# A change to a kernel

A Trainium2 kernel in Tile. Each change is traced through the code before it is run; then its result is given, and at the end why.

## The inputs

From the reference program:

~~~python
D_MODEL = 2048
BATCH = 1
SEQ = 256
DEPTH = 1
DA_HEADS = 8
DA_HEAD_DIM = 64
DA_V_DIM = 2 * DA_HEAD_DIM
NSA_HEADS = 16
NSA_KV_GROUPS = 4
NSA_HEADS_PER_GROUP = NSA_HEADS // NSA_KV_GROUPS
NSA_HEAD_DIM = 64
CMP_BLOCK = 32
CMP_STRIDE = 16
CMP_HIDDEN = 256
SLC_BLOCK = 64
SLC_TOPK = 16
N_LOCAL_BLOCKS = 2
WINDOW = 512
Q_BLOCK = 128
REL_BUCKETS = 32
REL_MAX_DIST = 128
REL_HEADS = DA_HEADS + NSA_HEADS
PEER_HEADS = 8
PEER_NKEYS = 128
PEER_EXPERTS = PEER_NKEYS * PEER_NKEYS
PEER_KEY_DIM = 128
PEER_TOPK = 16
PEER_CHUNK = 128
DN_ALPHA = (2 * DEPTH) ** 0.25
DN_BETA = (8 * DEPTH) ** -0.25
LN_EPS = 1e-5
NEG = -1e30
FORCE_SCORE = 1e4
DA_QK_W = DA_HEADS * 2 * DA_HEAD_DIM
DA_V_W = DA_HEADS * DA_V_DIM
NSA_Q_W = NSA_HEADS * NSA_HEAD_DIM
NSA_KV_W = NSA_KV_GROUPS * NSA_HEAD_DIM
NSA_GATE_W = 3 * NSA_HEADS
IN_SIZES = (DA_QK_W, DA_QK_W, DA_V_W, NSA_Q_W, NSA_KV_W, NSA_KV_W, NSA_KV_W, NSA_KV_W, NSA_KV_W, NSA_KV_W, NSA_GATE_W, D_MODEL, D_MODEL)
~~~

The reference program's inputs, by name, type and shape:

~~~text
x: float32 [1, 256, 2048]
w_in: float32 [1, 2048, 9776]
da_lam_q: float32 [1, 2, 64]
da_lam_k: float32 [1, 2, 64]
da_subln_g: float32 [1, 128]
cmp_pe_k: float32 [1, 32, 64]
cmp_w1_k: float32 [1, 2048, 256]
cmp_w2_k: float32 [1, 256, 64]
cmp_pe_v: float32 [1, 32, 64]
cmp_w1_v: float32 [1, 2048, 256]
cmp_w2_v: float32 [1, 256, 64]
w_branch_da: float32 [1, 1024, 2048]
w_branch_nsa: float32 [1, 1024, 2048]
w_out: float32 [1, 2048, 2048]
ln1_g: float32 [1, 2048]
ln1_b: float32 [1, 2048]
peer_wq: float32 [1, 2048, 1024]
peer_subkey1: float32 [1, 128, 64]
peer_subkey2: float32 [1, 128, 64]
peer_u: float32 [1, 16384, 2048]
peer_v: float32 [1, 16384, 2048]
ln2_g: float32 [1, 2048]
ln2_b: float32 [1, 2048]
rel_bias: float32 [32, 24]
~~~

## The kernel

This version passes the check below. Parts that the changes do not touch are left out, as marked.

~~~python
import math
from contextlib import ExitStack
import numpy as np
import concourse.bass as bass
import concourse.tile as tile
from concourse import mybir
from concourse._compat import with_exitstack
F32 = mybir.dt.float32
F32R = mybir.dt.float32r
F16 = mybir.dt.float16
U32 = mybir.dt.uint32
I32 = mybir.dt.int32
AF = mybir.ActivationFunctionType
OP = mybir.AluOpType
AX = mybir.AxisListType
PSUM = bass.MemoryType.PSUM
DRAM = bass.MemoryType.DRAM
S = 256
D = 2048
KT = 16
HALF = 1024
ALPHA = 2.0 ** 0.25
EPS = 1e-5
BIG = 3.0e38
NEG = -1e30
NCB = 15
NCAND = 50
I2 = 128
GSCALE = 2.0 ** 14
GCOST = 1.2
WARM = 12
CHUNKS = (
    ("qd0", "T", 512), ("qd1", "T", 512), ("kd0", "T", 512), ("kd1", "T", 512),
    ("vd0", "N", 512), ("vd1", "N", 512), ("cc", "T", 512), ("kk", "T", 512),
# ... lines 35 to 38 left out
CAND_SEGS = ((0, 1, 16), (1, 1, 8), (2, 1, 5), (3, 1, 4), (4, 1, 3), (5, 3, 2), (8, 8, 1))
def dap(t, offset, ap):
    return bass.AP(tensor=t.tensor, offset=t.offset + offset, ap=ap)
class Stream:
    def __init__(self, nc, pool, nraw, nsplit):
        self.nc = nc
        self.pool = pool
        self.nraw = nraw
        self.nsplit = nsplit
        self.jobs = []
        self.raw = {}
        self.parts = {}
        self.loaded = 0
        self.split_to = 0
        self.pos = 0
        self.cap = None
        self.depth = 2
    def add(self, src, width, kind="split", dest=None):
        self.jobs.append((src, width, kind, dest))
    def load_to(self, n):
        while self.loaded < min(n, len(self.jobs)):
            src, width, _, _ = self.jobs[self.loaded]
            t = self.pool.tile([128, HALF], F32, name="raw", bufs=self.nraw)
            self.nc.sync.dma_start(t[:, :width], src)
            self.raw[self.loaded] = t
            self.loaded += 1
    def split_upto(self, n, sub=None):
        sub = sub or self.nc.vector
        while self.split_to < min(n, len(self.jobs), self.cap or n):
            i = self.split_to
            self.load_to(i + 1)
            _, width, kind, dest = self.jobs[i]
            raw = self.raw.pop(i)
            if kind == "split":
                his, los = [], []
                nb = 1 if width <= 512 else 2
                w = width // nb
                for b in range(nb):
                    hi = self.pool.tile([128, 512], F32R, name="hi", bufs=self.nsplit)
                    lo = self.pool.tile([128, 512], F32R, name="lo", bufs=self.nsplit)
                    r = raw[:, b * w:b * w + w]
                    self.nc.scalar.copy(hi[:, :w], r)
                    sub.tensor_tensor(lo[:, :w], r, hi[:, :w].bitcast(F32), op=OP.subtract)
                    his.append(hi[:, :w])
                    los.append(lo[:, :w])
                self.parts[i] = (his, los)
            elif kind == "dest":
                hv, lv = dest()
                self.nc.scalar.copy(hv, raw[:, :width])
                sub.tensor_tensor(lv, raw[:, :width], hv.bitcast(F32), op=OP.subtract)
                self.parts[i] = None
            else:
                self.parts[i] = (raw,)
            self.split_to += 1
    def take(self):
        i = self.pos
        self.pos += 1
        self.split_upto(i + 1)
        return self.parts.pop(i)
    def ahead(self):
        self.split_upto(self.pos + self.depth)
        self.load_to(self.split_to + self.nraw)
@with_exitstack
def block_kernel(ctx, tc, x, xT, w_in, rel_bias, onehot, lamq, lamk, subln_g, pe, w1, w2k, w2v, cmask,
                 wbda, wbnsa, wout, ln1_gT, ln1_bT, ln1_g, ln1_b, wq, subk, u, v, ln2_g, ln2_b, out):
    nc = tc.nc
    V, A, PE, GP = nc.vector, nc.scalar, nc.tensor, nc.gpsimd
    ctx.enter_context(tc.manual_schedule())
    const = ctx.enter_context(tc.tile_pool(name="const", bufs=1))
    stream = ctx.enter_context(tc.tile_pool(name="stream", bufs=3))
    dram = ctx.enter_context(tc.tile_pool(name="dram", bufs=1, space=DRAM))
    psctx = ExitStack()
    ps = psctx.enter_context(tc.tile_pool(name="ps", bufs=1, space=PSUM))
    W = Stream(nc, stream, 3, 6)
    deferred = []
    late = []
    slots = []
    state = {"c": 0.0}
    def flush(every=False):
        for q in (deferred, late) if every else (deferred,):
            for f in q:
                f()
            q.clear()
    def step(fn, credit=1.0):
        part = W.take()
        flush()
        now, late[:] = list(late), []
        state["c"] = min(state["c"] + credit, 2.0)
        post = None
        while credit and slots and state["c"] > 0 and post is None:
            cost, pre, post = slots.pop(0)
            state["c"] -= cost
            if pre:
                pre()
        for f in now:
            f()
        W.ahead()
        fn(*(part or ()))
        if post:
            post()
    def drain():
        flush(True)
        while slots:
            _, pre, post = slots.pop(0)
            if pre:
                pre()
            if post:
                post()
            flush()
    def bg(cost, pre, post=None):
        slots.append((cost, pre, post))
    def bank(name, bufs):
        return ps.tile([128, 512], F32, name=name, bufs=bufs)
    def mm(o, a, b, start, stop):
        PE.matmul(o, a, b, start=start, stop=stop, skip_group_check=True)
    def mm_T(bk, his, los, mh, ml, k0, klast):
        for a, (h, l) in enumerate(zip(his, los)):
            k = k0 + a
            for cb in range(4):
                o = bk[cb // 2][:, 256 * (cb % 2):256 * (cb % 2) + 256]
                cs = slice(128 * cb, 128 * cb + 128)
                mm(o, h[:, cs], mh[:, k, :], k == 0 and cb % 2 == 0, False)
                mm(o, h[:, cs], ml[:, k, :], False, False)
                mm(o, l[:, cs], mh[:, k, :], False, k == klast)
    def mm_N(bk, his, los, sh, sl, k0, tiles, kfirst=0, klast=15):
        for a, (h, l) in enumerate(zip(his, los)):
            k = k0 + a
            for t in tiles:
                ts = slice(128 * t, 128 * t + 128)
                mm(bk[t], sh[:, k, ts], h, k == kfirst, False)
                mm(bk[t], sh[:, k, ts], l, False, False)
                mm(bk[t], sl[:, k, ts], h, False, k == klast)
    def halves(pair):
        return [[t[:, 0:512], t[:, 512:1024]] for t in pair]
    def identity(pool):
        t = pool.tile([128, 128], F32, name="ident")
        GP.memset(t, 0.0)
        GP.affine_select(out=t, in_=t, compare_op=OP.not_equal, fill=1.0, base=0,
                         pattern=[[-1, 128]], channel_multiplier=1)
        return t
    eps = const.tile([128, 1], F32, name="eps")
    V.memset(eps, EPS)
    bias_d = dram.tile([24, 383], F32, name="bias_d")
    skew_d = dram.tile([24, 128, 383], F32, name="skew_d")
    h_d = dram.tile([128, 2, D], F32, name="h_d")
    act_d = dram.tile([I2 // 2, 128, 512], F32, name="act_d")
    pL = ExitStack()
    lp = pL.enter_context(tc.tile_pool(name="lp", bufs=1))
    ident = identity(lp)
    warm = bank("tp", 1)
    for _ in range(WARM):
        mm(warm[:, 0:128], ident, ident, True, True)
    pX = ExitStack()
    xp = pX.enter_context(tc.tile_pool(name="xp", bufs=1))
    pA = ExitStack()
    xhi = xp.tile([128, KT, S], F32R, name="xhi")
    xlo = xp.tile([128, KT, S], F32R, name="xlo")
    def x_job(k, n):
        W.add(dap(xT, k * S, [[KT * S, 128], [1, n * S]]), n * S, "dest",
              lambda: [t[:, k:k + n, :].rearrange("p a b -> p (a b)") for t in (xhi, xlo)])
        plan.append(("x", None, 0, 0, n // 4))
    plan = []
    off = 0
    for name, form, width in CHUNKS:
        for j in range(8):
            if off == 0:
                x_job(0, 2)
                for b in range(2):
                    W.add(dap(w_in, 512 * b, [[1024, 128], [1, 512]]), 512)
                    plan.append((name, form, width, 0, b))
                x_job(2, 2)
            else:
                if name == "qd0" and j % 2 == 0:
                    x_job(2 * j, 4)
                W.add(dap(w_in, off, [[2 * width, 128], [1, 2 * width]]), 2 * width)
                plan.append((name, form, width, j, 0))
            off += 256 * width
            if name == "qn1":
                W.add(dap(w1, j * 128 * 1024, [[1024, 128], [1, 1024]]), 1024, "raw")
                plan.append(("w1", None, j // 4, j % 4, 0))
    for n in range(4):
        for br, wt in ((0, wbda), (1, wbnsa)):
            for j in range(4):
                W.add(dap(wt, (n * 4 + j) * 128 * 1024, [[1024, 128], [1, 1024]]), 1024)
    hold = {}
    for n in range(4):
        for j in range(8):
            W.add(dap(wout, (n * 8 + j) * 128 * 1024, [[1024, 128], [1, 1024]]), 1024,
                  *(("dest", lambda j=j: hold[j]) if n == 3 and j < 6 else ()))
    for n in range(2):
        for j in range(8):
            W.add(dap(wq, (n * 8 + j) * 128 * 1024, [[1024, 128], [1, 1024]]), 1024,
                  *(("dest", lambda: hold["q"]) if n == 0 and j == 3 else ()))
    for i2 in range(I2):
        for j in range(2):
            W.add(dap(u, (2 * i2 + j) * 128 * 1024, [[1024, 128], [1, 1024]]), 1024)
    W.load_to(3)
    ap_ = pA.enter_context(tc.tile_pool(name="attn", bufs=1))
    early = lp.tile([128, 4096], F32, name="gd")
    relb = ap_.tile([64, 24], F32, name="relb")
    oneh = early[0:64, 0:383]
    GP.memset(relb, NEG)
    GP.dma_start(relb[0:32, :], rel_bias)
    GP.dma_start(oneh, onehot)
    brow = early[0:24, 384:767]
    def bias_mm():
        bps = bank("lg", 2)
        PE.matmul(bps[0:24, 0:383], relb, oneh, start=True, stop=True)
        deferred.append(lambda: V.tensor_copy(brow, bps[0:24, 0:383]))
    def bias_skew(k):
        if k == 0:
            nc.sync.dma_start(bias_d, brow)
        else:
            nc.sync.dma_start(skew_d[6 * k - 6:6 * k],
                              dap(bias_d, 383 * 6 * (k - 1), [[383, 6], [0, 128], [1, 383]]))
    for _ in range(12):
# ... lines 255 to 258 left out
        bg(4, lambda k=k: bias_skew(k))
    def bcast(dst, src, n):
        GP.dma_start(dst, dap(src, 0, [[0, 128], [1, n]]))
    lq = early[:, 768:896]
    lk = early[:, 896:1024]
    gsub = ap_.tile([128, 128], F32, name="gsub")
# ... lines 265 to 267 left out
    cm = ap_.tile([128, 2, 2, NCB], F32, name="cm")
    GP.dma_start(cm, cmask)
    pet = ap_.tile([128, 2, 16], F32, name="pet")
    GP.dma_start(pet, pe)
    w2ks = ap_.tile([128, 2, 128], F32, name="w2ks")
    w2vs = ap_.tile([128, 2, 64], F32, name="w2vs")
# ... lines 274 to 276 left out
    nlam = ap_.tile([128, 1], F32, name="nlam")
    lsum = ap_.tile([128, 2], F32, name="lsum")
    lam_init = 0.8 - 0.6 * math.exp(0.0)
    def lam():
        V.tensor_tensor(lq, lq, lk, op=OP.mult)
        V.tensor_reduce(out=lsum, in_=lq.rearrange("p (a b) -> p a b", a=2), op=OP.add, axis=AX.X)
        A.activation(lsum, lsum, AF.Exp)
        V.tensor_tensor(nlam, lsum[:, 1:2], lsum[:, 0:1], op=OP.subtract)
        V.tensor_scalar(nlam, nlam, -lam_init, None, op0=OP.add)
    bg(1, lam)
    qdT = ap_.tile([128, 8, S], F32, name="qdT")
    kdT = ap_.tile([128, 8, S], F32, name="kdT")
    qs = [ap_.tile([128, 8, S], F32R, name=f"qs{i}") for i in range(2)]
    vd = ap_.tile([128, 2, 1024], F32, name="vd")
    khi = ap_.tile([128, 4, 2, S], F32R, name="khi")
    klo = ap_.tile([128, 4, 2, S], F32R, name="klo")
    vm = ap_.tile([128, 2, 560], F32, name="vm")
    cT = early[:, 1024:2048].rearrange("p (a s) -> p a s", a=4)
    AT = [early[:, 2048 + 1024 * i:2048 + 1024 * i + 960].rearrange("p (a g c) -> p a g c", a=16, g=4)
          for i in range(2)]
    gt = {}
    hidK = ap_.tile([128, 2, 4, NCB], F32, name="hidK")
    hidV = ap_.tile([128, 2, 4, 4, 32], F32, name="hidV")
    kcT = ap_.tile([128, 4, 2, 16], F32, name="kcT")
    vcb = ap_.tile([128, 4, 256], F32, name="vcb")
    on = lp.tile([128, 2, D], F32, name="r1")
# ... lines 303 to 305 left out
    gsig = ap_.tile([128, 2, 48], F32, name="gsig")
# ... lines 307 to 309 left out
    def evac_T(name, acc, *bs):
        for b in bs:
# ... lines 312 to 327 left out
            elif name[0] == "g":
                nm = "gd" if name[1] < "4" else "gn"
                if nm not in gt:
                    gt[nm] = lp.tile([128, KT, S], F32, name=nm)
                k = 4 * (int(name[1]) % 4) + 2 * b
                A.copy(gt[nm][:, k:k + 2, :], src)
            elif name == "kk":
                for o in range(2):
                    here, there = slice(64 * o, 64 * o + 64), slice(64 - 64 * o, 128 - 64 * o)
                    A.copy(khi[here, o::2, b, :], src[here])
                    V.tensor_tensor(klo[here, o::2, b, :], src[here], khi[here, o::2, b, :].bitcast(F32),
                                    op=OP.subtract)
                    for kt in (khi, klo):
                        GP.tensor_copy(kt[there, o::2, b, :], kt[here, o::2, b, :])
            else:
                A.copy(cT[:, 2 * b:2 * b + 2, :], src)
        if name == "cc" and 1 in bs:
            for i, (kv, g) in enumerate([(kv, g) for kv in range(2) for g in range(4)]):
                slots.insert(i, (0.6, lambda kv=kv, g=g: build_AT(kv, g), None))
    def evac_N(name, width, acc):
        for t in range(2):
            dst = vd if name[1] == "d" else vm
            k = int(name[2]) * width
            A.copy(dst[:, t, k:k + width], acc[t][:, :width])
        if name == "vm1":
            A.activation(gsig, vm[:, :, 512:560], AF.Exp, scale=-1.0)
            V.tensor_scalar(gsig, gsig, 1.0, None, op0=OP.add)
            V.reciprocal(gsig, gsig)
    def build_AT(kv, g):
        src = cT[64 * (g % 2):64 * (g % 2) + 64, 2 * kv + g // 2, :]
        for jj in range(2):
            s = bass.AP(tensor=src.tensor, offset=src.offset + jj, ap=[list(src.ap[0]), [2, 16], [16, NCB]])
            V.tensor_tensor(AT[kv][64 * jj:64 * jj + 64, :, g, :], s,
                            pet[64 * jj:64 * jj + 64, kv, :, None].to_broadcast([64, 16, NCB]), op=OP.add)
    tbs = {}
    def load_tb(h):
        if h < 24 and h not in tbs:
            t = ap_.tile([128, S], F32, name="tb", bufs=4)
            GP.dma_start(t, dap(skew_d, h * 128 * 383 + 127, [[382, 128], [1, S]]))
            tbs[h] = t
    units = [("da", h) for h in range(8)] + [(br, h) for h in range(16) for br in ("slc", "win")]
    ust = {}
    def u_logits(un):
        kind, h = un
        st = ust.setdefault(un, {})
        if kind == "da":
            load_tb(h)
            load_tb(h + 1)
# ... lines 376 to 396 left out
    def u_softmax(un):
        kind, h = un
# ... lines 399 to 402 left out
        nm = ap_.tile([128, 4], F32, name="nm", bufs=3)
        sm = ap_.tile([128, 4], F32, name="sm", bufs=6)
        st["P"] = []
        for m, lg in enumerate(st["lg"]):
            P = ap_.tile([128, 384], F32, name="P", bufs=4)
# ... lines 408 to 414 left out
        rs = ap_.tile([128, 4], F32, name="rs", bufs=6)
        V.reciprocal(rs[:, 0:2 * n], sm[:, 0:2 * n])
        if kind == "da":
            c = ap_.tile([128, 2], F32, name="cda", bufs=3)
# ... lines 419 to 432 left out
    def u_trans(un):
        st = ust[un]
        tp = bank("tp", 1)
        P = st["P"][0]
        for b in range(3):
            PE.transpose(tp[:, 128 * b:128 * b + 128], P[:, 128 * b:128 * b + 128], ident)
        st["tp"] = tp
    def u_evac(un):
        st = ust[un]
        wt = ap_.tile([128, 384], F32, name="wt", bufs=3)
        if un[1] % 2 == 0:
            A.copy(wt, st["tp"][:, 0:384])
        else:
            V.tensor_copy(wt, st["tp"][:, 0:384])
        st["wt"] = wt
    def u_pv(un):
        kind, h = un
        st = ust[un]
        if kind == "da":
            n, vv, c0 = 128, vd, h * 128
        else:
            n, vv, c0 = 64, vm, (0 if kind == "slc" else 256) + (h // 4) * 64
        pv = bank("pv", 1)
        wt = st["wt"]
        mm(pv[:, n:2 * n], wt[:, 0:128], vv[:, 0, c0:c0 + n], True, False)
        mm(pv[:, n:2 * n], wt[:, 128:256], vv[:, 1, c0:c0 + n], False, True)
        mm(pv[:, 0:n], wt[:, 256:384], vv[:, 0, c0:c0 + n], True, True)
        st["pv"] = pv
    def u_out(un):
        kind, h = un
        st = ust.pop(un)
        rs, pv = st["rs"], st["pv"]
        for t in range(2):
            r = rs[:, 1 - t:2 - t]
            if kind == "da":
                V.tensor_scalar(o_sb[:, t, h * 128:h * 128 + 128], pv[:, t * 128:t * 128 + 128], r, None, op0=OP.mult)
            else:
                d = n_sb[:, t, h * 64:h * 64 + 64]
                V.scalar_tensor_tensor(d, pv[:, t * 64:t * 64 + 64], r, d, op0=OP.mult, op1=OP.add)
    def pipeline(us, pace):
        n = len(us)
        for k in range(n + 5):
            def pre(k=k):
                if 0 <= k - 1 < n:
                    u_softmax(us[k - 1])
                if 0 <= k - 3 < n:
                    u_evac(us[k - 3])
                if 0 <= k - 5 < n:
                    u_out(us[k - 5])
            def post(k=k):
                if 0 <= k < n:
                    u_logits(us[k])
                if 0 <= k - 2 < n:
                    u_trans(us[k - 2])
                if 0 <= k - 4 < n:
                    u_pv(us[k - 4])
            bg(pace, pre, post)
    def da_finish():
        st = {}
        def squares(t):
            if t == 0:
                st["sq"] = ap_.tile([128, 2, 1024], F32, name="vd")
                st["ss"] = ap_.tile([128, 2, 8], F32, name="ss")
            sq = st["sq"][:, t, :]
            V.tensor_tensor(sq, o_sb[:, t, :], o_sb[:, t, :], op=OP.mult)
            V.tensor_reduce(out=st["ss"][:, t, :], in_=sq.rearrange("p (h e) -> p h e", h=8), op=OP.add, axis=AX.X)
        def rms():
            ss = st["ss"]
            A.activation(ss, ss, AF.Sqrt, scale=1.0 / 128.0, bias=eps)
            V.reciprocal(ss, ss)
            V.tensor_scalar(ss, ss, 1.0 - lam_init, None, op0=OP.mult)
        def scale(t):
            ov = o_sb[:, t, :].rearrange("p (h e) -> p h e", h=8)
            V.tensor_tensor(ov, ov, st["ss"][:, t, :, None].to_broadcast([128, 8, 128]), op=OP.mult)
            V.tensor_tensor(ov, ov, gsub[:, None, :].to_broadcast([128, 8, 128]), op=OP.mult)
        bg(2, lambda: squares(0))
        bg(2, lambda: squares(1))
        bg(1, rms)
        bg(2, lambda: scale(0))
        bg(2, lambda: scale(1))
    def to_T(src, hi, lo):
        def part(b):
            tp = bank("tp", 1)
            for a in range(2):
                for t in range(2):
                    PE.transpose(tp[:, 256 * a + 128 * t:256 * a + 128 * t + 128],
                                 src[:, t, (2 * b + a) * 128:(2 * b + a) * 128 + 128], ident)
            def ev():
                tv = tp.rearrange("p (a s) -> p a s", a=2)
                A.copy(hi[:, 2 * b:2 * b + 2, :], tv)
                V.tensor_tensor(lo[:, 2 * b:2 * b + 2, :], tv, hi[:, 2 * b:2 * b + 2, :].bitcast(F32),
                                op=OP.subtract)
            deferred.append(ev)
        return part
    hps = {}
    def w1_step(kv, j, raw):
        if j == 0:
            hps[kv] = bank("acc", 4)
        wv = raw.rearrange("p (a n) -> p a n", a=4)
        for a in range(4):
            jt = 4 * j + a
            for b in range(2):
                mm(hps[kv][:, 64 * b:64 * b + 60], wv[:, a, 128 * b:128 * b + 128],
                   AT[kv][:, jt, :, :], jt == 0 and b == 0, jt == 15)
        if j == 3:
            late.append(lambda: w1_evac(kv))
    def w1_evac(kv):
        src = hps[kv][:, 0:128].rearrange("p (b n) -> p b n", b=2)[:, :, 0:60]
        if kv == 0:
            A.activation(hidK, src.rearrange("p b (g c) -> p b g c", g=4), AF.Gelu_apprx_tanh)
        else:
            hv = ap_.tile([128, 2, 60], F32, name="hv")
            A.activation(hv, src, AF.Gelu_apprx_tanh)
            for b in range(2):
                V.tensor_copy(hidV[:, b, :, :, 0:NCB],
                              hv[:, b, :].rearrange("p (g c) -> p g c", g=4)[:, :, None, :]
                              .to_broadcast([128, 4, 4, NCB]))
    def cmp_kv():
        p = bank("tp", 1)
        for b in range(2):
            mm(p[:, 0:60], w2ks[:, b, :], hidK[:, b, :, :], b == 0, b == 1)
        for g in range(4):
            for b in range(2):
                mm(p[:, 64 + 64 * g:128 + 64 * g], hidV[:, b, g, :, :], w2vs[:, b, :], False, b == 1)
        def ev():
            for o in range(2):
                here = slice(64 * o, 64 * o + 64)
                V.tensor_copy(kcT[here, :, o, 0:NCB], p[here, 0:60].rearrange("p (g c) -> p g c", g=4))
            for r in range(4):
                V.tensor_copy(vcb[32 * r:32 * r + 32, :, 64 * r:64 * r + 64],
                              p[32 * r:32 * r + 32, 64:320].rearrange("p (g d) -> p g d", g=4))
        deferred.append(ev)
    cst = {}
    def cmp_logits():
        lg = bank("lg", 2)
        for t in range(2):
            for hp in range(8):
                mm(lg[:, t * 256 + hp * 32:t * 256 + hp * 32 + 32],
                   qnT[:, hp // 4, hp % 4, t * 128:t * 128 + 128], kcT[:, hp // 2, :, :], True, True)
        cst["lg"] = lg.rearrange("p (t h c) -> p t h c", t=2, h=16)
    def cmp_softmax():
        Pc = ap_.tile([128, 2, 16, 32], F32, name="hidV")
        GP.memset(Pc, 0.0)
        mx = ap_.tile([128, 2, 16], F32, name="cmx")
# ... lines 577 to 586 left out
    def cmp_weights():
        Pc, mx = cst["P"], cst["r"]
        for t in range(2):
            p1 = Pc[:, t, :, 0:NCB]
            V.tensor_tensor(p1, p1, cm[:, t, 1, None, :].to_broadcast([128, 16, NCB]), op=OP.mult)
            V.tensor_reduce(out=mx[:, t, :], in_=p1, op=OP.add, axis=AX.X)
        V.tensor_scalar(mx, mx, 1e-30, None, op0=OP.max)
        V.reciprocal(mx, mx)
        for t in range(2):
            V.tensor_tensor(mx[:, t, :], mx[:, t, :],
                            gsig[:, t, :].rearrange("p (h b) -> p h b", b=3)[:, :, 0], op=OP.mult)
    def cmp_trans(t):
        tp = bank("tp", 1)
        for b in range(4):
            PE.transpose(tp[:, 128 * b:128 * b + 128],
                         cst["P"][:, t, 4 * b:4 * b + 4, :].rearrange("p a b -> p (a b)"), ident)
        def ev():
            cw = ap_.tile([128, 512], F32, name="cw")
            A.copy(cw, tp)
            cst["w"] = cw
        deferred.append(ev)
    def cmp_pv(t, b):
        pv = bank("pv", 1)
        for a in range(2):
            g = 2 * b + a
            mm(pv[:, 256 * a:256 * a + 256], cst["w"][:, 128 * g:128 * g + 128], vcb[:, g, :], True, True)
        def ev():
            V.tensor_tensor(n_sb[:, t, 512 * b:512 * b + 512].rearrange("p (h d) -> p h d", h=8),
                            pv.rearrange("p (h d) -> p h d", h=8),
                            cst["r"][:, t, 8 * b:8 * b + 8, None].to_broadcast([128, 8, 64]), op=OP.mult)
        deferred.append(ev)
    parts = {}
    def parts_of(nm, tags):
        parts[nm] = [ap_.tile([128, 8, S], F32R, name=tag) for tag in tags]
    acc = {}
    for name, form, width, j, half in plan:
        if name == "x":
            step(lambda: None, half)
            continue
        if name == "w1":
            step(lambda raw, kv=width, jj=j: w1_step(kv, jj, raw), 0)
            continue
        if name == "cc" and j == 1:
            pipeline(units[:8], 2.9)
            da_finish()
            bg(1, lambda: parts_of("a", ("qdT", "kdT")))
            for b in range(4):
                bg(1, None, lambda b=b: to_T(o_sb, *parts["a"])(b))
        if name == "g0" and j == 0:
            bg(1, None, cmp_kv)
            bg(1, None, cmp_logits)
# ... lines 638 to 647 left out
        if form == "T":
            def fn(hi, lo, j=j, half=half):
                if j == 0 and half == 0:
                    acc["b"] = [bank("acc", 4) for _ in range(2)]
                mm_T(acc["b"], hi, lo, xhi, xlo, 2 * j + half, 15)
            step(fn, 0.5 if name == "qd0" and j == 0 else 1)
            if j == 7:
                def ev(name=name, b=acc["b"]):
                    evac_T(name, b, 0)
                    late.append(lambda: evac_T(name, b, 1))
                late.append(ev)
        else:
            def fn(hi, lo, j=j, width=width):
                if j == 0:
                    acc["b"] = [bank("acc", 4) for _ in range(2)]
                mm_N([b[:, :width] for b in acc["b"]], hi, lo, xhi, xlo, 2 * j, (0, 1))
# ... lines 664 to 666 left out
    mhi = xp.tile([128, KT, S], F32R, name="xhi")
    mlo = xp.tile([128, KT, S], F32R, name="xlo")
    def gates(nm, n, b):
        return gt[nm][:, 4 * n + 2 * b:4 * n + 2 * b + 2, :]
    def sigmoids(nm, n):
        g = gt[nm][:, 4 * n:4 * n + 4, :]
        A.activation(g, g, AF.Sigmoid)
    def merge_a(n, bk):
        sigmoids("gd", n)
        for b in range(2):
            gd = gates("gd", n, b)
            V.tensor_tensor(gd, bk[b].rearrange("p (a s) -> p a s", a=2), gd, op=OP.mult)
    def merge_b(n, bk, b):
        gd, gn = gates("gd", n, b), gates("gn", n, b)
        V.tensor_tensor(gn, bk[b].rearrange("p (a s) -> p a s", a=2), gn, op=OP.mult)
        V.tensor_tensor(gd, gd, gn, op=OP.add)
    def merge_parts(n, b):
        k = 4 * n + 2 * b
        gd = gates("gd", n, b)
        A.copy(mhi[:, k:k + 2, :], gd)
        V.tensor_tensor(mlo[:, k:k + 2, :], gd, mhi[:, k:k + 2, :].bitcast(F32), op=OP.subtract)
    def merge(n, bk):
        bg(1, lambda: [sigmoids("gn", n), merge_b(n, bk, 0)])
        bg(1, lambda: [merge_b(n, bk, 1), merge_parts(n, 0)])
        bg(1, lambda: merge_parts(n, 1))
    for n in range(4):
        for br in range(2):
# ... lines 694 to 697 left out
            for j in range(4):
                def fn(hi, lo, j=j):
                    mm_T(bk, hi, lo, shi, slo, 2 * j, 7)
                step(fn)
# ... lines 702 to 707 left out
    r1 = lp.tile([128, 2, D], F32, name="r1")
    xt = lp.tile([128, 2, D], F32, name="gd")
# ... lines 710 to 713 left out
    st1 = const.tile([128, 2, 4, 6], F32, name="st")
    pH = ExitStack()
    hp = pH.enter_context(tc.tile_pool(name="hold", bufs=1))
    for j in range(2, 6):
        hold[j] = [hp.tile([128, HALF], F32R, name=f"h{x}{j}") for x in "hl"]
    hgn = lp.tile([128, 4, HALF], F32R, name="gn")
# ... lines 720 to 722 left out
    g1T = const.tile([128, KT], F32, name="g1T")
    b1T = const.tile([128, KT], F32, name="b1T")
    GP.dma_start(g1T, ln1_gT)
    GP.dma_start(b1T, ln1_bT)
    def residual(r, st, h, bk, t, n):
        d = r[:, t, n * 512:n * 512 + 512]
        V.scalar_tensor_tensor(d, h[:, t, n * 512:n * 512 + 512], ALPHA, bk, op0=OP.mult, op1=OP.add)
        V.bn_stats(out=st[:, t, n, :], in_=d)
    W.cap = W.pos + 33
    for n in range(4):
        bk = [bank("acc", 4) for _ in range(2)]
        def out_mm(j, hi, lo, ts_, bk=bk, **flags):
            mm_N(bk, hi, lo, mhi, mlo, 2 * j, ts_, **flags)
        for j in range(8):
            def fn(*parts, j=j):
                if n == 3:
                    hold[j] = parts or halves(hold[j])
                out_mm(j, *(parts or hold[j]), (0, 1) if n < 3 else (0,))
# ... lines 741 to 745 left out
    def stats(st, t):
        mv = const.tile([128, 2], F32, name="mv", bufs=2)
        rstd = const.tile([128, 1], F32, name="rstd", bufs=2)
        V.bn_aggr(out=mv, in_=st[:, t, :, :].rearrange("p a b -> p (a b)"))
        A.activation(rstd, mv[:, 1:2], AF.Sqrt, bias=eps)
        V.reciprocal(rstd, rstd)
        return mv, rstd
    def norm(t):
        residual(r1, st1, xt, bk[t], t, 3)
        mv, rstd = stats(st1, t)
        for n in range(4):
            d = r1[:, t, n * 512:n * 512 + 512]
            V.tensor_scalar(d, d, mv[:, 0:1], rstd, op0=OP.subtract, op1=OP.mult)
    norm(0)
    pY = ExitStack()
    yp = pY.enter_context(tc.tile_pool(name="yp", bufs=1, side="right"))
    yhi = yp.tile([128, KT, S], F32R, name="yhi")
    ylo = yp.tile([128, KT, S], F32R, name="ylo")
    def y_trans(t):
        tps = []
        for c in range(4):
            tp = bank(*(("lg", 2) if c < 2 else ("tp", 1) if c == 2 else ("pv", 1)))
            for a in range(4):
                PE.transpose(tp[:, 128 * a:128 * a + 128], r1[:, t, (4 * c + a) * 128:(4 * c + a) * 128 + 128], ident)
            tps.append(tp)
        return tps
    def y_parts(t, tps, sub_eng):
        def sub(c, yt):
            h, l = [y[:, 4 * c:4 * c + 4, 128 * t:128 * t + 128] for y in (yhi, ylo)]
            sub_eng.tensor_tensor(l, yt, h.bitcast(F32), op=OP.subtract)
        last = None
        for c, tp in enumerate(tps):
            yt = hp.tile([128, 4, 128], F32, name="yt", bufs=2)
# ... lines 779 to 790 left out
    def out_1(js):
        for j in js:
            out_mm(j, *hold[j], (1,), kfirst=12, klast=11)
    out_1((6, 7, 0, 1))
    W.cap, W.depth = None, 2
# ... lines 796 to 812 left out
    slotT = yp.tile([128, 4, S], F16, name="slotT")
    tk = pT.enter_context(tc.tile_pool(name="tk", bufs=1, side="right"))
    gb = lp.tile([128, 2, D], F32, name="gd")
    def rows_of(dst, src, q):
        c = slice(HALF * q, HALF * q + HALF)
        GP.dma_start(dst[:, c], dap(src, HALF * q, [[0, 128], [1, HALF]]))
    for i, src in enumerate((ln1_g, ln1_b)):
# ... lines 820 to 823 left out
    iota = tk.tile([128, 64], F32, name="iota")
    GP.iota(iota, pattern=[[1, 64]], base=0, channel_multiplier=0, allow_small_or_imprecise_dtypes=True)
    sk = tk.tile([128, 256], F32, name="sk")
# ... lines 827 to 829 left out
    sc = tk.tile([128, 2, 8, 256], F32, name="sc")
    vv = tk.tile([128, 2, 8, 2, 16], F32, name="vv")
    ix = tk.tile([128, 2, 8, 2, 16], U32, name="ix")
    ixf = tk.tile([128, 2, 8, 2, 16], F32, name="ixf")
    cand = tk.tile([128, 2, 8, NCAND], F32, name="cand")
    cid = tk.tile([128, 2, 8, NCAND], F32, name="cid")
    best = tk.tile([128, 2, 8, 16], F32, name="best")
    pos = tk.tile([128, 2, 8, 16], U32, name="pos")
    posf = tk.tile([128, 2, 8, 16], F32, name="posf")
    eid = tk.tile([128, 2, 8, 16], F32, name="eid")
    eidi = tk.tile([128, 2, 8, 16], I32, name="eidi")
    sel = tk.tile([128, 3, 2, 128], F32, name="sel")
    gsum = tk.tile([128, 2, 8], F32, name="gsum")
    qrow = tk.tile([128, 2, 512], F32, name="qrow")
    qts = {}
    def h_rows():
        for t in range(2):
            for n in range(4):
                c = slice(n * 512, n * 512 + 512)
                d = r1[:, t, c]
                GP.tensor_tensor(d, d, gb[:, 0, c], op=OP.mult)
                GP.tensor_tensor(d, d, gb[:, 1, c], op=OP.add)
            GP.dma_start(h_d[:, t, :], r1[:, t, :])
    def q_rows():
        qts[0] = tk.tile([128, 4, S], F32, name="qt", bufs=2)
        for t in range(2):
            A.copy(qrow[:, t, :], bkq[t])
    def q_trans(t):
        tp = bank("tp", 1)
        for a in range(4):
            PE.transpose(tp[:, 128 * a:128 * a + 128], qrow[:, t, 128 * a:128 * a + 128], ident_k)
        deferred.append(lambda: A.copy(qts[0][:, :, 128 * t:128 * t + 128], tp.rearrange("p (a s) -> p a s", a=4)))
    def q_evac(bk):
        qts[1] = tk.tile([128, 4, S], F32, name="qt", bufs=2)
        for b in range(2):
            A.copy(qts[1][:, 2 * b:2 * b + 2, :], bk[b].rearrange("p (a s) -> p a s", a=2))
    def scores(h):
        lg = bank("lg", 2)
        for t in range(2):
            mm(lg[:, 256 * t:256 * t + 256], qts[h // 4][:, h % 4, 128 * t:128 * t + 128], sk, True, True)
        deferred.append(lambda: A.copy(sc[:, :, h, :], lg.rearrange("p (t n) -> p t n", t=2)))
    def top16(items):
        for src, o, i in items:
            V.max(out=o[:, 0:8], in_=src)
        ws = []
        for src, o, i in items:
            V.max_index(out=i[:, 0:8], in_max=o[:, 0:8], in_values=src)
            w = tk.tile([128, 128], F32, name="wk", bufs=4)[:, 0:src.shape[-1]]
            V.match_replace(out=w, in_to_replace=o[:, 0:8], in_values=src, imm_value=-BIG)
            ws.append(w)
        for (src, o, i), w in zip(items, ws):
            V.max(out=o[:, 8:16], in_=w)
        for (src, o, i), w in zip(items, ws):
            V.max_index(out=i[:, 8:16], in_max=o[:, 8:16], in_values=w)
    def key_top(h, t):
        top16([(sc[:, t, h, 128 * b:128 * b + 128], vv[:, t, h, b, :], ix[:, t, h, b, :]) for b in range(2)])
# ... lines 886 to 888 left out
        for src, dst in ((vv, cand), (ixf, cid)):
# ... lines 890 to 902 left out
    def cand_top(t, h):
        top16([(cand[:, t, k, :], best[:, t, k, :], pos[:, t, k, :]) for k in (h, h + 1)])
    eqs = {}
    def pick(t, h):
        if h == 0:
            V.tensor_copy(posf[:, t], pos[:, t])
        eq = tk.tile([128, 16, NCAND], F32, name="eq", bufs=2)
# ... lines 910 to 931 left out
    def sel_T(t):
        tp = bank("tp", 1)
        for c in range(3):
            PE.transpose(tp[:, 128 * c:128 * c + 128], sel[:, c, t, :], ident_k)
        def ev():
            ts = slice(128 * t, 128 * t + 128)
            A.copy(slotT[:, 0:2, ts], tp[:, 0:256].rearrange("p (c s) -> p c s", c=2))
            A.activation(slotT[:, 2, ts], tp[:, 256:384], AF.Copy, scale=GSCALE)
            V.scalar_tensor_tensor(slotT[:, 3, ts], tp[:, 256:384], GSCALE, slotT[:, 2, ts],
                                   op0=OP.mult, op1=OP.subtract)
        deferred.append(ev)
# ... lines 943 to 945 left out
    HI = I2 // 2
    NP = I2 // 2
    def open_G(i):
        if i == 0:
            h_rows()
            pL.close()
        else:
            pT.close()
            gs["oh"] = pO.enter_context(tc.tile_pool(name="ohp", bufs=1, side="right"))
            gs["n0"] = len(stashed)
            keys = gs["keys"] = gs["oh"].tile([128, 128], F16, name="keys")
            GP.iota(keys, pattern=[[1, 128]], base=0, channel_multiplier=0, allow_small_or_imprecise_dtypes=True)
        gp = pG[i].enter_context(tc.tile_pool(name=f"gp{i}", bufs=1))
        gs["G", i] = gp.tile([128, HI, S], F32, name=f"G{i}")
# ... lines 960 to 978 left out
        bg(2.5, lambda t=t: cands(t))
# ... lines 980 to 983 left out
        bg(1.5, lambda t=t: gate(t))
        bg(0.5, None, lambda t=t: sel_T(t))
    def G_pair(p):
        q = p % (NP // 2)
        return gs["G", p // (NP // 2)][:, 2 * q:2 * q + 2, :].rearrange("p a s -> p (a s)")
    def g_onehot(q):
        oa = gs["oh"].tile([128, 4, 128], F16, name="oa", bufs=2)
        eq = gs["oh"].tile([128, 4, 128], F16, name="eq", bufs=1)
        ob = gs["oh"].tile([128, 2, 4, 128], F16, name="ob", bufs=2)
        key1, key2, ghi, glo = [slotT[:, c, 4 * q:4 * q + 4, None].to_broadcast([128, 4, 128]) for c in range(4)]
        keys = gs["keys"][:, None, :].to_broadcast([128, 4, 128])
        V.tensor_tensor(eq, keys, key2, op=OP.is_equal)
        GP.tensor_tensor(ob[:, 0], eq, ghi, op=OP.mult)
        GP.tensor_tensor(ob[:, 1], eq, glo, op=OP.mult)
        V.tensor_tensor(oa, keys, key1, op=OP.is_equal)
        gs[q] = (oa, ob)
    def g_mm(q):
        gps = bank("lg", 2)
        oa, ob = gs.pop(q)
        for k in range(4):
            for c in range(2):
                mm(gps[:, 128 * k:128 * k + 128], oa[:, k, :], ob[:, c, k, :], k == 0 and c == 0, c == 1)
        def ev():
            gv = gps.rearrange("p (t i) -> p i t", t=4)
            ts = slice(4 * q, 4 * q + 4)
            n0 = min(2 * gs["n0"], HI)
            g0, g1 = gs["G", 0], gs["G", 1]
            V.scalar_tensor_tensor(g0[:, 0:n0, ts], gv[:, 0:n0, :], 1.0 / GSCALE, g0[:, 0:n0, ts],
                                   op0=OP.mult, op1=OP.mult)
            if n0 < HI:
                A.activation(g0[:, n0:HI, ts], gv[:, n0:HI, :], AF.Copy, scale=1.0 / GSCALE)
            A.activation(g1[:, :, ts], gv[:, HI:I2, :], AF.Copy, scale=1.0 / GSCALE)
            if q == 63:
                gs["done"] = True
                pO.close()
# ... lines 1019 to 1021 left out
        bg(GCOST, lambda q=q: g_onehot(q) if q < 64 else None, lambda q=q: g_mm(q - 1) if q else None)
    stashed, spilled = [], []
    for p in range(NP):
        bk = bank("acc", 4)
        for b in range(2):
            for j in range(2):
                def fn(hi, lo, b=b, j=j):
                    o = bk[:, 256 * b:256 * b + 256]
                    for a in range(8):
                        k = 8 * j + a
                        h, l = [x[a // 4][:, 128 * (a % 4):128 * (a % 4) + 128] for x in (hi, lo)]
                        mm(o, h, yhi[:, k, :], k == 0 and b == 0, False)
                        mm(o, h, ylo[:, k, :], False, False)
                        mm(o, l, yhi[:, k, :], False, k == 15)
                step(fn)
        def ev(p=p, bk=bk):
            if ("G", 1) not in gs and p < NP // 2:
                A.activation(G_pair(p), bk, AF.Gelu_apprx_tanh)
                stashed.append(p)
                return
            act = yp.tile([128, 512], F32, name="act", bufs=1)
            A.activation(act, bk, AF.Gelu_apprx_tanh)
            if gs["done"]:
                V.tensor_tensor(G_pair(p), act, G_pair(p), op=OP.mult)
            else:
                A.dma_start(act_d[p], act)
                spilled.append(p)
# ... lines 1049 to 1052 left out
    held = [(NP - 2, 0), (NP - 2, 1), (NP - 1, 0), (NP - 1, 1)]
# ... lines 1054 to 1059 left out
    w0 = pG[2].enter_context(tc.tile_pool(name="w0", bufs=1))
    back = {}
    wsp = {}
    def reload(n):
        if n < NP and vorder[n] in spilled:
            t = wp.tile([128, 512], F32, name="back", bufs=3)
            GP.dma_start(t, act_d[vorder[n]])
            back[n] = t
    def wsplit(n):
        if n >= NP:
            return
        g = G_pair(vorder[n])
        if n in back:
            V.tensor_tensor(g, back.pop(n), g, op=OP.mult)
        pool, bufs = (wp, 3) if n else (w0, 1)
        whi = pool.tile([128, 512], F32R, name="whi", bufs=bufs)
        wlo = pool.tile([128, 512], F32R, name="wlo", bufs=bufs)
        A.copy(whi, g)
        V.tensor_tensor(wlo, g, whi.bitcast(F32), op=OP.subtract)
        wsp[n] = (whi, wlo)
# ... lines 1080 to 1084 left out
    vps = ctx.enter_context(tc.tile_pool(name="vps", bufs=1, space=PSUM, reuse_waits="tile"))
    wp = ctx.enter_context(tc.tile_pool(name="wp", bufs=1, side="right"))
    acc = [[vps.tile([128, 512], F32, name=f"o{t}{c}") for c in range(4)] for t in range(2)]
    second_half = [n for n in range(NP) if vorder[n] >= NP // 2]
    st2 = const.tile([128, 2, 4, 6], F32, name="st")
    fin = {}
    def open_tail():
        pG[1].close()
        fp = ctx.enter_context(tc.tile_pool(name="fp", bufs=1))
        fin["h"] = fp.tile([128, 2, D], F32, name="hb")
        fin["g"] = fp.tile([128, 2, D], F32, name="g2")
# ... lines 1096 to 1099 left out
        for i, src in enumerate((ln2_g, ln2_b)):
            for q in range(2):
                pieces.append(lambda i=i, src=src, q=q: rows_of(fin["g"][:, i, :], src, q))
        for n, b in held[:3]:
            for j in range(2):
                last_hold[n, b, j] = [fp.tile([128, HALF], F32R, name=f"v{x}{n}{b}{j}") for x in "hl"]
    pieces = []
    def v_mm(n, b, j, hi, lo, ts_, cs=(0, 1)):
        whi, wlo = wsp[n]
        first = n == 0 and b == 0
        last = n == NP - 1 and b == 1
        for t in ts_:
            ws = slice(256 * b + 128 * t, 256 * b + 128 * t + 128)
            for w, m, f, l in ((whi, hi, first, False), (whi, lo, False, False), (wlo, hi, False, last)):
                for c in cs:
                    mm(acc[t][2 * j + c], w[:, ws], m[c], f, l)
    for n in range(3):
        reload(n)
    for n in range(NP):
# ... lines 1119 to 1129 left out
                def fn(*parts):
                    if (n, b) in held:
                        parts = last_hold[n, b, j] = parts or halves(last_hold[n, b, j])
                    v_mm(n, b, j, *parts, (0,) if (n, b) in held else (0, 1))
# ... lines 1134 to 1137 left out
        if n == NP - 12:
            A.activation(const.tile([128, 1], F32, name="rstd", bufs=2), eps, AF.Sqrt)
# ... lines 1140 to 1143 left out
    def chunk(t, n):
        return h2[:, t, n * 512:n * 512 + 512], slice(n * 512, n * 512 + 512)
    def store(t, n):
        d, c = chunk(t, n)
        nc.sync.dma_start(out[t, :, c], d)
    def by_pool(t, n, mv, rstd):
        if n == 0:
            nmr = fin["n", t] = const.tile([128, 1], F32, name="nmr", bufs=2)
            V.scalar_tensor_tensor(nmr, mv[:, 0:1], -1.0, rstd, op0=OP.mult, op1=OP.mult)
        d, c = chunk(t, n)
        A.activation(d, d, AF.Identity, scale=rstd, bias=fin["n", t])
        GP.tensor_tensor(d, d, g2[:, 0, c], op=OP.mult)
        GP.tensor_tensor(d, d, g2[:, 1, c], op=OP.add)
        store(t, n)
    def by_dve(t, n, mv, rstd):
        d, c = chunk(t, n)
        V.scalar_tensor_tensor(d, d, mv[:, 0:1], g2[:, 0, c], op0=OP.subtract, op1=OP.mult)
        V.scalar_tensor_tensor(d, d, rstd, g2[:, 1, c], op0=OP.mult, op1=OP.add)
        store(t, n)
# ... lines 1163 to 1176 left out
_SHAPE = (1, 256, 2048)
def _tiles(w, width):
    w = np.asarray(w)
    K, N = w.shape
    return w.reshape(K // 256, 2, 128, N // width, width).transpose(3, 0, 2, 1, 4).reshape(-1)
def _buckets():
    n = np.maximum(255 - np.arange(383), 0)
    nf = np.maximum(n, 1).astype(np.float32)
    large = 16 + (np.log(nf / np.float32(16)) / np.float32(math.log(8)) * np.float32(16)).astype(np.int32)
    b = np.where(n < 16, n, np.minimum(large, 31))
    e = np.zeros((64, 383), np.float32)
    valid = 255 - np.arange(383) >= 0
    e[b[valid], np.arange(383)[valid]] = 1.0
    e[32, ~valid] = 1.0
    return e
def _cmask():
    q = np.arange(256).reshape(2, 128)
    ok = (np.arange(NCB)[None, None, :] * 16 + 31) <= q[:, :, None]
    m = np.stack([np.where(ok, 0.0, NEG), ok.astype(np.float64)], axis=2)
    return np.ascontiguousarray(m.transpose(1, 0, 2, 3)).astype(np.float32)
# ... lines 1197 to 1208 left out
    w1 = np.stack([i["cmp_w1_k"][0], i["cmp_w1_v"][0]])
# ... lines 1210 to 1238 left out
_ARGS = ["x", "xT", "w_in", "rel_bias", "onehot", "lamq", "lamk", "subln_g", "pe", "w1", "w2k", "w2v", "cmask",
         "wbda", "wbnsa", "wout", "ln1_gT", "ln1_bT", "ln1_g", "ln1_b", "wq", "subk", "u", "v", "ln2_g", "ln2_b"]
def kernel(**inputs):
# ... lines 1242 to 1246 left out
    for name in _ARGS:
        a = np.ascontiguousarray(laid[name])
        arrays[f"in_{name}_dram"] = a
        args.append(nc.dram_tensor(f"in_{name}_dram", a.shape, mybir.dt.from_np(a.dtype), kind="ExternalInput").ap())
    args.append(nc.dram_tensor("out_0_dram", (2, 128, D), F32, kind="ExternalOutput").ap())
# ... lines 1252 to 1256 left out
~~~

## The check

Each version is built for the chip and then run in the instruction-level simulator with its race detector on. The run must end, and the outputs must be finite and agree with the reference within bounds. A version can fail by a data race, a semaphore race, a deadlock, NaN or inf, wrong values, a read of memory that it has not written, or a refusal by the build. The simulator fills memory that was never written with NaN and refuses most reads of bytes that still belong to an earlier tile. Tile gives a tile its slot at its first write; tiles of one tag take their slots in the order in which the code first writes them, while other ready work may be reordered; a deadlock over slots is found when the kernel is built.

## Change 1, to the kernel above

~~~diff
--- before.py
+++ after.py
@@ -28,7 +28,7 @@
 I2 = 128
 GSCALE = 2.0 ** 14
 GCOST = 1.2
-WARM = 12
+WARM = 14
 CHUNKS = (
     ("qd0", "T", 512), ("qd1", "T", 512), ("kd0", "T", 512), ("kd1", "T", 512),
     ("vd0", "N", 512), ("vd1", "N", 512), ("cc", "T", 512), ("kk", "T", 512),
@@ -53,12 +53,13 @@
         self.pos = 0
         self.cap = None
         self.depth = 2
-    def add(self, src, width, kind="split", dest=None):
-        self.jobs.append((src, width, kind, dest))
+    def add(self, src, width, kind="split", dest=None, into=None):
+        self.jobs.append((src, width, kind, dest, into))
     def load_to(self, n):
         while self.loaded < min(n, len(self.jobs)):
-            src, width, _, _ = self.jobs[self.loaded]
-            t = self.pool.tile([128, HALF], F32, name="raw", bufs=self.nraw)
+            src, width, _, _, t = self.jobs[self.loaded]
+            if t is None:
+                t = self.pool.tile([128, HALF], F32, name="raw", bufs=self.nraw)
             self.nc.sync.dma_start(t[:, :width], src)
             self.raw[self.loaded] = t
             self.loaded += 1
@@ -67,7 +68,7 @@
         while self.split_to < min(n, len(self.jobs), self.cap or n):
             i = self.split_to
             self.load_to(i + 1)
-            _, width, kind, dest = self.jobs[i]
+            _, width, kind, dest, _ = self.jobs[i]
             raw = self.raw.pop(i)
             if kind == "split":
                 his, los = [], []
@@ -97,7 +98,13 @@
         return self.parts.pop(i)
     def ahead(self):
         self.split_upto(self.pos + self.depth)
-        self.load_to(self.split_to + self.nraw)
+        self.load_ahead()
+    def load_ahead(self):
+        n, free = self.split_to, self.nraw
+        while n < len(self.jobs) and (free or self.jobs[n][4] is not None):
+            free -= self.jobs[n][4] is None
+            n += 1
+        self.load_to(n)
 @with_exitstack
 def block_kernel(ctx, tc, x, xT, w_in, rel_bias, onehot, lamq, lamk, subln_g, pe, w1, w2k, w2v, cmask,
                  wbda, wbnsa, wout, ln1_gT, ln1_bT, ln1_g, ln1_b, wq, subk, u, v, ln2_g, ln2_b, out):
@@ -195,8 +202,10 @@
     xlo = xp.tile([128, KT, S], F32R, name="xlo")
     def x_job(k, n):
         W.add(dap(xT, k * S, [[KT * S, 128], [1, n * S]]), n * S, "dest",
-              lambda: [t[:, k:k + n, :].rearrange("p a b -> p (a b)") for t in (xhi, xlo)])
+              lambda: [t[:, k:k + n, :].rearrange("p a b -> p (a b)") for t in (xhi, xlo)],
+              xraw[:, k * S:(k + n) * S])
         plan.append(("x", None, 0, 0, n // 4))
+    xraw = lp.tile([128, KT * S], F32, name="gn")
     plan = []
     off = 0
     for name, form, width in CHUNKS:
@@ -214,7 +223,7 @@
                 plan.append((name, form, width, j, 0))
             off += 256 * width
             if name == "qn1":
-                W.add(dap(w1, j * 128 * 1024, [[1024, 128], [1, 1024]]), 1024, "raw")
+                W.add(dap(w1, j * 128 * 1024, [[1024, 128], [1, 1024]]), 1024)
                 plan.append(("w1", None, j // 4, j % 4, 0))
     for n in range(4):
         for br, wt in ((0, wbda), (1, wbnsa)):
@@ -232,7 +241,7 @@
     for i2 in range(I2):
         for j in range(2):
             W.add(dap(u, (2 * i2 + j) * 128 * 1024, [[1024, 128], [1, 1024]]), 1024)
-    W.load_to(3)
+    W.load_ahead()
     ap_ = pA.enter_context(tc.tile_pool(name="attn", bufs=1))
     early = lp.tile([128, 4096], F32, name="gd")
     relb = ap_.tile([64, 24], F32, name="relb")
@@ -294,6 +303,7 @@
     cT = early[:, 1024:2048].rearrange("p (a s) -> p a s", a=4)
     AT = [early[:, 2048 + 1024 * i:2048 + 1024 * i + 960].rearrange("p (a g c) -> p a g c", a=16, g=4)
           for i in range(2)]
+    AThi, ATlo = [], []
     gt = {}
     hidK = ap_.tile([128, 2, 4, NCB], F32, name="hidK")
     hidV = ap_.tile([128, 2, 4, 4, 32], F32, name="hidV")
@@ -344,6 +354,8 @@
         if name == "cc" and 1 in bs:
             for i, (kv, g) in enumerate([(kv, g) for kv in range(2) for g in range(4)]):
                 slots.insert(i, (0.6, lambda kv=kv, g=g: build_AT(kv, g), None))
+            for kv in range(2):
+                slots.insert(8 + kv, (1.0, lambda kv=kv: split_AT(kv), None))
     def evac_N(name, width, acc):
         for t in range(2):
             dst = vd if name[1] == "d" else vm
@@ -359,6 +371,14 @@
             s = bass.AP(tensor=src.tensor, offset=src.offset + jj, ap=[list(src.ap[0]), [2, 16], [16, NCB]])
             V.tensor_tensor(AT[kv][64 * jj:64 * jj + 64, :, g, :], s,
                             pet[64 * jj:64 * jj + 64, kv, :, None].to_broadcast([64, 16, NCB]), op=OP.add)
+    def split_AT(kv):
+        if kv == 0:
+            t = lp.tile([128, 4096], F32R, name="gn")
+            views = [t[:, 960 * i:960 * i + 960].rearrange("p (a g c) -> p a g c", a=16, g=4) for i in range(4)]
+            AThi.extend(views[0:2])
+            ATlo.extend(views[2:4])
+        A.copy(AThi[kv], AT[kv])
+        GP.tensor_tensor(ATlo[kv], AT[kv], AThi[kv].bitcast(F32), op=OP.subtract)
     tbs = {}
     def load_tb(h):
         if h < 24 and h not in tbs:
@@ -486,7 +506,11 @@
                     u_trans(us[k - 2])
                 if 0 <= k - 4 < n:
                     u_pv(us[k - 4])
-            bg(pace, pre, post)
+            if pace < 2:
+                bg(pace, pre, post)
+            else:
+                bg(1, pre)
+                bg(pace - 1, None, post)
     def da_finish():
         st = {}
         def squares(t):
@@ -525,28 +549,39 @@
             deferred.append(ev)
         return part
     hps = {}
-    def w1_step(kv, j, raw):
+    def w1_step(kv, j, his, los):
         if j == 0:
             hps[kv] = bank("acc", 4)
-        wv = raw.rearrange("p (a n) -> p a n", a=4)
+        o = hps[kv][0:60, 0:256]
         for a in range(4):
             jt = 4 * j + a
+            h, l = [w[a // 2][:, 256 * (a % 2):256 * (a % 2) + 256] for w in (his, los)]
+            ah, al = [t[:, jt, :, :] for t in (AThi[kv], ATlo[kv])]
+            mm(o, ah, h, jt == 0, False)
+            mm(o, ah, l, False, False)
+            mm(o, al, h, False, jt == 15)
+        if j == 3 and kv == 1:
+            late.append(w1_evac)
+    def w1_evac():
+        hid = early[0:60, 1024:1536].rearrange("p (k n) -> p k n", k=2)
+        for kv in range(2):
+            A.copy(hid[:, kv, :], hps[kv][0:60, 0:256])
+        slots.insert(0, (1, None, lambda: w1_trans(hid)))
+    def w1_trans(hid):
+        tp = bank("acc", 4)
+        for kv in range(2):
             for b in range(2):
-                mm(hps[kv][:, 64 * b:64 * b + 60], wv[:, a, 128 * b:128 * b + 128],
-                   AT[kv][:, jt, :, :], jt == 0 and b == 0, jt == 15)
-        if j == 3:
-            late.append(lambda: w1_evac(kv))
-    def w1_evac(kv):
-        src = hps[kv][:, 0:128].rearrange("p (b n) -> p b n", b=2)[:, :, 0:60]
-        if kv == 0:
-            A.activation(hidK, src.rearrange("p b (g c) -> p b g c", g=4), AF.Gelu_apprx_tanh)
-        else:
+                PE.transpose(tp[:, 120 * kv + 60 * b:120 * kv + 60 * b + 60], hid[:, kv, 128 * b:128 * b + 128],
+                             ident[0:60, 0:60])
+        def ev():
+            A.activation(hidK, tp[:, 0:120].rearrange("p (b g c) -> p b g c", b=2, g=4), AF.Gelu_apprx_tanh)
             hv = ap_.tile([128, 2, 60], F32, name="hv")
-            A.activation(hv, src, AF.Gelu_apprx_tanh)
+            A.activation(hv, tp[:, 120:240].rearrange("p (b n) -> p b n", b=2), AF.Gelu_apprx_tanh)
             for b in range(2):
                 V.tensor_copy(hidV[:, b, :, :, 0:NCB],
                               hv[:, b, :].rearrange("p (g c) -> p g c", g=4)[:, :, None, :]
                               .to_broadcast([128, 4, 4, NCB]))
+        deferred.append(ev)
     def cmp_kv():
         p = bank("tp", 1)
         for b in range(2):
@@ -624,10 +659,10 @@
             step(lambda: None, half)
             continue
         if name == "w1":
-            step(lambda raw, kv=width, jj=j: w1_step(kv, jj, raw), 0)
+            step(lambda hi, lo, kv=width, jj=j: w1_step(kv, jj, hi, lo), 0)
             continue
         if name == "cc" and j == 1:
-            pipeline(units[:8], 2.9)
+            pipeline(units[:8], 2.65)
             da_finish()
             bg(1, lambda: parts_of("a", ("qdT", "kdT")))
             for b in range(4):
~~~

### Trace

1. The hunks in order.
- `WARM` goes from 12 to 14: two more matmuls into the `tp` bank.
- `add`, `load_to`, `split_upto`: jobs carry a fifth field `into`, which replaces the `raw` tile.
- `ahead`/`load_ahead`: the load horizon counts only jobs that need a `raw` slot (3).
- `x_job`: x lands in `xraw`, an `lp` tile [128, 4096] F32 of tag `gn`.
- w1 jobs change from "raw" to "split", taking tags `hi`/`lo` (6 each).
- `W.load_to(3)` becomes `W.load_ahead()`.
- `AThi`, `ATlo`: views of a second `gn` tile, filled by `split_AT` in slots 8 and 9.
- `pipeline`: at pace 2 or more, pre and post become two slots.
- `w1_step`, `w1_evac`, `w1_trans`: the product is turned over, two `acc` banks are kept, `hid` lies in `early`, and a third `acc` bank takes transposes.
- The DA pace becomes 2.65.

2. `WARM`: each matmul is `mm(warm[:, 0:128], ident, ident, True, True)`, with start set and nothing accumulated. Count does not matter to values. Closed.

3. `load_ahead`, first call. `split_to` = 0, free = 3. Jobs: x(0,2) into, w b=0 (free 2), w b=1 (free 1), x(2,2) into, w j=1 (free 0), x(4,4) into, w j=2 stops. Six loads, three in `raw`. Middle trip: with `split_to` = s, jobs from s on hold at most three `raw` tiles, and every job below s has had both its reads traced in `split_upto`. Can a DMA on the sync queue wait for a reader not yet traced? No: the fourth `raw` tile is only requested once `split_to` has passed an older non-x job. Last trip: `n < len(self.jobs)` ends the loop. Far from x jobs the result equals `split_to + nraw`.

4. `xraw`. It is assigned after `def x_job` but before the first call in the plan loop, so the closure finds it. Columns k*S to (k+n)*S: x(0,2) gives 0..511, x(2,2) 512..1023, then j = 2, 4, 6 give 1024..2047, 2048..3071, 3072..4095. `raw[:, :width]` with width n*S is exactly the slice. DMA writes it, `scalar.copy` and the subtract read it. Closed.

5. Tag `gn` in `lp`, one slot of 16 KiB. Users in code order: `xraw` (read last in qd0), the `split_AT` tile (first written after cc), `gt["gn"]` (evacuation of g4), `hgn`. Each is 4096 x 4 bytes, and the tag already coexisted with the attention pool, so its peak does not grow. Does an old tile have a reader after the next one's first write? `xraw` is consumed by qd0's x steps; `AThi`/`ATlo` are read in w1 steps beside qn1. Part of `CHUNKS` is left out, but `if name == "g0" and j == 0: bg(1, None, cmp_kv)` already wants w1's result near g0, before g4. Closed as far as printed.

6. w1 as "split": width 1024 gives nb = 2, two hi and two lo. With depth 2, the current job plus two ahead hold 2 + 4 = 6 tiles, equal to `nsplit`. A seventh hi waits for an earlier step's matmuls, already traced. `parts` is (his, los), and the lambda now takes hi, lo. Consistent.

7. `split_AT` timing. cc j=7 adds `ev`; kk j=0 runs half 0; kk j=1 runs half 1 and inserts eight builds at 0..7, then splits at 8 and 9. Cost 8 x 0.6 + 2 x 1.0 = 6.8, after a debt of at most about 2. kk has six steps left; a qn0 chunk before qn1 would give eight more. `CHUNKS` there is left out, so this is not guessed at further; with qn0 in between the splits precede the first w1 step comfortably. Split 0 follows all eight builds, and it fills the lists that split 1 uses.

8. `split_AT` operands. Views of 960 columns, four of them = 3840 of 4096, none overlapping. `A.copy` writes F32R; Pool subtracts SBUF from SBUF, with no PSUM operand. ScalarE writes `AThi`, Pool reads it: different engines, and Tile adds the wait through the tile's accesses. PE reads both later. The written areas cover every column that w1 reads: jt 0..15, g 0..3, c 0..14.

9. `w1_step`. lhsT `ah` is [128, 4, 15] = 60 columns, rhs `h` [128, 256], output [60, 256] in one bank, 1 KiB per partition. The old layout was "p (a n)" with n = 256; a = 0, 1 come from his[0] and a = 2, 3 from his[1], offsets 0 and 256. Start at jt = 0 only on the first of three products; the other 47 matmuls add. Each kv owns its bank, so no start clears another group's bits, as the Trainium skill's PSUM page warns could happen. A stationary F32R operand written as [128, 4, 15]: is it refused? The Trainium skill does not say. Stationary operands of several dims do appear (`hidV[:, b, g, :, :]`), but in F32. This stays a residual doubt.

10. `acc` banks, four. qn0 used two; its halves are evacuated in the steps of qn1 j=0 and w1 kv=0 j=0, each before `fn`. qn1 takes two at j=0, hps[0] the next, hps[1] after qn1 j=4: four live. qn1 j=7 adds `ev`; the w1 kv=1 j=3 step runs `ev` (half 0), leaving late = [half 1, w1_evac]. The next chunk's first step runs both before `fn`, then requests two banks: all four old ones have been read. Is the fifth request, `w1_trans`, ever short? It needs one while the new chunk holds two. No deadlock.

11. `hid` in `early[0:60, 1024:1536]` overlays `cT`. `cT`'s last readers are the builds, before split 0, hence before w1. `AT` starts at column 2048, untouched. `early` (tag `gd`) is next claimed by `gt["gd"]` at g0's evacuation, at least eight credited steps after `w1_evac`; `w1_trans` sits at slot 0 and the debt is at most about 2. Order holds.

12. `w1_trans`: input [60, 128], identity `ident[0:60, 0:60]`, output [128, 60] at 0, 60, 120, 180. Columns 0..119 feed hidK as (b, g, c) = 2 x 4 x 15; 120..239 feed hv as (b, 60). The gc order matches `ah`. Could `cmp_kv` come first? It is appended to the end behind DA slots, which cost 13 x 2.65 = 34.45 plus the finish; kk, qn0, qn1 and any vm chunks do not exhaust them, and the deferred `ev` is flushed at the next step.

13. Pipeline split. 2.65 is at least 2, so slots alternate pre(k), post(k) with costs 1 and 1.65. The k order of softmax, evac, out, logits, trans, pv is unchanged. Something may fall between: builds, splits or `w1_trans`. None uses `tp`, `lg` or `pv`; `w1_trans` uses `acc`. So the single `tp` bank held from trans(k-2) to the next pre is not requested by another. `step` handles `pre` = None, and so does `drain`. The bodies of `u_logits` and `u_softmax` are partly left out, but their call order is kept.

14. Weighing: no fault followed to a failure. The riskiest new access is keeping both `hps` banks until `w1_evac`, closed by `late.append(w1_evac)` running before the next chunk's `fn`; the reuse of `gn` is closed by w1 preceding g4's evacuation. What remains is the F32R stationary operand written as [128, 4, 15] and the unseen chunk order. Forecast: the version passes.

Verdict before the run: it passes the check (chance of passing: 82 in 100).

### Result

The version passed the check.

## Why change 1 passed

A near version deadlocked:

~~~text
DeadlockException: Deadlock detected!
Tile hidV_4480 (needed by I-4481, InstMemset from kernel.py::605) is waiting for a slot of tag 'hidV' (without tag= or offset=, a tile's tag is its name) of pool 'attn' (bufs=1); all of that tag's slots are held by hidV_144.
Tile gd_3952 (needed by I-3953, InstTensorCopy from kernel.py::344) is waiting for a slot of tag 'gd' (without tag= or offset=, a tile's tag is its name) of pool 'lp' (bufs=1); all of that tag's slots are held by gd_115.
[cut]
~~~

From that version to this one (the hunks that bear on the fault; 4 others are left out):

~~~diff
--- before.py
+++ after.py
@@ -556,21 +561,21 @@
             mm(o, ah, l, False, False)
             mm(o, al, h, False, jt == 15)
-        if j == 3:
-            late.append(lambda: w1_evac(kv))
-    def w1_evac(kv):
-        hid = early[0:60, 1024 + 256 * kv:1280 + 256 * kv]
-        A.copy(hid, hps[kv][0:60, 0:256])
-        bg(1, None, lambda: w1_trans(kv, hid))
-    def w1_trans(kv, hid):
-        tp = bank("tp", 1)
-        for b in range(2):
-            PE.transpose(tp[:, 60 * b:60 * b + 60], hid[:, 128 * b:128 * b + 128], ident[0:60, 0:60])
-        src = tp[:, 0:120].rearrange("p (b n) -> p b n", b=2)
+        if j == 3 and kv == 1:
+            late.append(w1_evac)
+    def w1_evac():
+        hid = early[0:60, 1024:1536].rearrange("p (k n) -> p k n", k=2)
+        for kv in range(2):
+            A.copy(hid[:, kv, :], hps[kv][0:60, 0:256])
+        slots.insert(0, (1, None, lambda: w1_trans(hid)))
+    def w1_trans(hid):
+        tp = bank("acc", 4)
+        for kv in range(2):
+            for b in range(2):
+                PE.transpose(tp[:, 120 * kv + 60 * b:120 * kv + 60 * b + 60], hid[:, kv, 128 * b:128 * b + 128],
+                             ident[0:60, 0:60])
         def ev():
-            if kv == 0:
-                A.activation(hidK, src.rearrange("p b (g c) -> p b g c", g=4), AF.Gelu_apprx_tanh)
-                return
+            A.activation(hidK, tp[:, 0:120].rearrange("p (b g c) -> p b g c", b=2, g=4), AF.Gelu_apprx_tanh)
             hv = ap_.tile([128, 2, 60], F32, name="hv")
-            A.activation(hv, src, AF.Gelu_apprx_tanh)
+            A.activation(hv, tp[:, 120:240].rearrange("p (b n) -> p b n", b=2), AF.Gelu_apprx_tanh)
             for b in range(2):
                 V.tensor_copy(hidV[:, b, :, :, 0:NCB],
~~~

Why it holds: the new transpose step both reads `hid`, which lies in `early` (tag `gd`), and writes `hidK` and `hidV`. Both tags have one slot and both are claimed again soon: `gd` by `gt[nm]` in `evac_T`, `hidV` by `Pc` in `cmp_softmax`. So `w1_trans` and its deferred `ev` must come before those claims in code order. `slots.insert(0, (1, None, lambda: w1_trans(hid)))` does that, running ahead of the queued DA slots and of `cmp_kv`, `cmp_logits` and the softmax.

The near version used `bg(1, None, lambda: w1_trans(kv, hid))`, which appends. That puts the transpose behind the queued DA slots, so its read of `hid` comes after g0's evacuation has claimed `gd`.

The message fits. `hidV_4480`, needed by a Memset (likely `GP.memset(Pc, 0.0)`), waits while `hidV_144` holds the slot. `gd_3952` waits on `gd_115`, likely `early`, still owed the read of `hid`. The holder `gd_115` has accesses placed after the new claim; the remaining accesses of `hidV_144` are likely stuck behind that.

The rule comes from the message and the check's text: one tag's tiles take slots in code order, and a slot frees only after all accesses of its old tile. The build finds this, so no program reaches a chip.

The trace in hindsight. The forecast was right. Step 11 decided it: slot 0 and the eight credited steps before g0's evacuation. Step 12 leaned on the unseen chunk list. The trace never tested the second `hidV` tile, claimed in `cmp_softmax`, and step 14 ranked the `acc` banks above this order risk. Steps 5, 7 and 10 also rested on left-out chunk order. The pass settles, for this build and simulator, the doubt of step 9 about an F32R stationary operand written as [128, 4, 15], and the unseen order. It shows nothing about a chip.

To carry over. When a change moves the last read or write of a single-slot tile into a queued callback, check whether the callback is appended or inserted, and that it runs before every later first write under the same tag.
